# A change to a kernel

A Trainium2 kernel in raw Bass. Each change is traced through the code before it is run; then its result is given, and at the end why.

## The inputs

From the reference program:

~~~python
D_MODEL = 2048
BATCH = 1
SEQ = 256
DEPTH = 4
GRID_W = 64
CTX_LEN = 256
N_MIXERS = 3
EPS = 1e-6
F_GROUPS = 4
M_HEADS = 8
M_DQK = D_MODEL // (2 * M_HEADS)
M_DV = D_MODEL // M_HEADS
M_QK = M_HEADS * M_DQK
M_V = M_HEADS * M_DV
M_CHUNK = 64
M_IN = 2 * M_QK + 3 * M_V + 4 * M_HEADS
A_HEADS = 16
A_KV = 4
A_HD = 128
A_GROUP = A_HEADS // A_KV
A_Q = A_HEADS * A_HD
A_KVW = A_KV * A_HD
A_IN = 2 * A_Q + 2 * A_KVW
A_BLOCK = 128
A_ROT_AXIS = A_HD // 2
ROPE_THETA = 10000.0
N_FNET = (DEPTH + 2) // 3
N_MLSTM = (DEPTH + 1) // 3
N_ATTN = DEPTH // 3
DEPTH_2 = 1
N_HEADS = 16
HEAD_DIM = 64
N_KV = 4
HEADS_PER_KV = N_HEADS // N_KV
ATTN_WIDTH = N_HEADS * HEAD_DIM
KV_WIDTH = N_KV * HEAD_DIM
N_NSA_BRANCHES = 3
CMP_BLOCK = 32
CMP_STRIDE = 16
CMP_HIDDEN = 4 * HEAD_DIM
SEL_BLOCK = 64
N_SEL = 16
N_FORCED_LOCAL = 2
WINDOW = 512
Q_CHUNK = 32
FORCE_BONUS = 1e4
NEG_INF = -1e30
ROPE_THETA_2 = 500000.0
ROPE_DIM = HEAD_DIM // 4
HEAD_OUT_WIDTH = D_MODEL // N_HEADS
def setup_inputs(seed=0):
    out = dict(first_inputs(seed))
    for name, value in second_inputs(seed + 1).items():
        if name != "x":
            out[name + "_2"] = value
    return out
def setup_inputs(seed=0):
    import zlib
    import numpy as np
    out = dict(_drawn_inputs(seed))
    spreads = {}
    factors = {'norm_g': 3.314,
     'mlstm_hn': 8.0,
     'attn_qn': 8.0,
     'attn_kn': 8.0,
     'q_norm_g_2': 8.0,
     'k_norm_cmp_g_2': 8.0,
     'k_norm_slc_g_2': 8.0,
     'k_norm_swa_g_2': 8.0,
     'cmp_pos_emb_k_2': 8.0,
     'cmp_pos_emb_v_2': 6.128,
     'b_router_group_2': 8.0,
     'b_router_expert_2': 5.835}
    for name, (base, spread) in spreads.items():
        noise = np.random.default_rng([zlib.crc32(name.encode()), seed]).standard_normal(out[name].shape)
        drawn = base * np.exp(spread * noise) if base else spread * noise
        out[name] = __import__('jax').numpy.asarray(drawn.astype(out[name].dtype))
    for name, factor in factors.items():
        out[name] = (out[name] * factor).astype(out[name].dtype)
    return out
~~~

## The kernel

This version passes the check below. Parts that the changes do not touch are left out, as marked.

~~~python
import itertools
import numpy as np
import concourse.bass as bass
from concourse import mybir
from contextlib import ExitStack
F32 = mybir.dt.float32
I32 = mybir.dt.int32
F32R = mybir.dt.float32r
BF16 = mybir.dt.bfloat16
ALU = mybir.AluOpType
ACT = mybir.ActivationFunctionType
AX = mybir.AxisListType.X
# ... lines 13 to 25 left out
GC = GP // 4
# ... lines 27 to 32 left out
    def up(self, sig, *names):
        sig.n += sig.step
        for name in names:
            self.now.setdefault(name, []).append((sig.sem, sig.n))
        return sig.sem, sig.step
    def at(self, *names):
        return [t for name in names for t in self.known[name]] if self.known else []
# ... lines 40 to 47 left out
    def wait_ge(self, *tokens):
        for group in tokens:
            for sem, value in group:
                if value > self.seen.get(id(sem), 0):
                    self.seen[id(sem)] = value
                    self.engine.wait_ge(sem, value)
# ... lines 54 to 61 left out
def _program(nc, I, out, stack):
# ... lines 63 to 83 left out
    ADAB = sb("ADAB", [128, 4, 48])
# ... lines 85 to 88 left out
    SML = sb("SML", [128, 640])
# ... lines 90 to 96 left out
    mm_done, hi_done, act_done = sig("mm_done"), sig("hi_done"), sig("act_done")
# ... lines 98 to 112 left out
    L = Ledger()
    place = {}
# ... lines 115 to 125 left out
        at = [0]
# ... lines 127 to 129 left out
            ap = AR[:, at[0] - size:at[0]]
            return ap.rearrange(shape, **kw) if shape else ap
        return carve
    cv = carver()
    F_Z = [*(cv(512) for _ in range(4)), *(AR[:, NAR - 1536 + 512 * i:NAR - 1024 + 512 * i] for i in range(2))]
    F_TMP = [cv(512) for _ in range(2)]
    F_SD = [cv(516, "p (c s n) -> p c s n", c=2, s=2) for _ in range(2)]
    F_Q = [cv(258, "p (s n) -> p s n", s=2) for _ in range(2)]
    F_CT = AR[:, 6668:7180].rearrange("p (c n) -> p c n", c=2)
    cv = carver()
    M_QK = [cv(1024, "p (a n) -> p a n", a=2) for _ in range(2)]
    M_V = cv(4 * 257, "p (t n) -> p t n", t=4)
    M_O = cv(1024, "p (t n) -> p t n", t=4)
    M_HH = cv(1024, "p (t n) -> p t n", t=4)
    M_P = [cv(1536) for _ in range(2)]
    M_E2 = cv(512)
    M_IG, M_LF = M_P[0][:, 0:512], M_P[0][:, 512:1024]
    M_C, M_ONE = M_CS[0:104, 0:512], M_CS[0:104, 512:552]
    M_CU, M_MX, M_E1 = M_P[0][:, 1024:1536], M_P[1][:, 0:512], M_P[1][:, 512:1024]
    M_ACOL = SML[:, 0:160].rearrange("p (t r) -> p t r", t=4)
    M_ECOL = SML[:, 160:320].rearrange("p (t r) -> p t r", t=4)
# ... lines 151 to 156 stand in the diff
    cv(2048)
    A_KH, A_KL = (ARR[:, at:at + 2048].rearrange("p (g n) -> p g n", g=4) for at in (2048, 8192))
    A_QH, A_QL = (ARR[:, at:at + 512].rearrange("p (h n) -> p h n", h=2) for at in (10240, 10752))
    A_PM = [cv(1024, "p (t n) -> p t n", t=2) for _ in range(2)]
    A_PT = [cv(1024, "p (s n) -> p s n", s=4) for _ in range(2)]
    A_RAW = A_PM[1].rearrange("p t n -> p (t n)")
    A_TAB = A_PM[0].rearrange("p t n -> p (t n)")
    A_COS, A_SIN = (A_RAW[:, 256 * i:256 * i + 256].rearrange("p (t n) -> p t n", t=2) for i in range(2))
    A_GAIN = [A_RAW[:, 512 + 128 * i:640 + 128 * i].rearrange("p (t n) -> p t n", t=1) for i in range(4)]
    A_CQ, A_SQ = (SML[:, 256 * i:256 * i + 256].rearrange("p (t n) -> p t n", t=2) for i in range(2))
    A_CK, A_SK = (A_TAB[:, 256 * i:256 * i + 256].rearrange("p (t n) -> p t n", t=2) for i in range(2))
    A_TK = A_TAB[:, 512:1024]
    A_KN = [A_PT[i // 2].rearrange("p s n -> p (s n)")[:, 512 * (i % 2):512 * (i % 2) + 512] for i in range(4)]
    A_Z = [[YT[:, 2 * i + tb, 0:256] for tb in range(2)] for i in range(2)]
    A_QR = [[YT[:, 4 + 2 * i + tb, 0:256] for tb in range(2)] for i in range(2)]
    A_TQ = [YT[:, 8 + tb, 0:256] for tb in range(2)]
    A_Y = [YT[:, 10 + i, 0:256] for i in range(2)]
    A_QS = [SML[:, 512 + 4 * i:516 + 4 * i] for i in range(2)]
    A_ST = [[SML[:, 520 + 8 * i + 4 * tb:524 + 8 * i + 4 * tb] for tb in range(2)] for i in range(2)]
    A_KS = SML[:, 536:552]
    A_JUNK = [SQR[i // 4][:, 128 * (i % 4):128 * (i % 4) + 128] for i in range(8)]
# ... lines 178 to 199 left out
    N_KC, N_VC = SML[:, 0:60], SML[:, 60:316].rearrange("p (g d) -> p g d", g=4)
    N_KN, N_PSC = SML[:, 316:320], SML[:, 320:336]
    N_GT = SML[:, 336:432].rearrange("p (t n) -> p t n", t=2)
    N_ST = [SML[:, 432 + 16 * i:448 + 16 * i] for i in range(8)]
# ... lines 204 to 212 left out
    N_SS = [SML[:, 496 + 16 * u:512 + 16 * u] for u in range(3)]
    N_GR = SML[:, 60:252]
# ... lines 215 to 224 left out
    GN = SML[:, 592:640]
    GE, GG = SML[:, 560:576], SML[:, 576:592]
# ... lines 227 to 231 left out
    E_RT, E_R, E_R2 = SML[:, 8:10], SML[:, 10:12], SML[:, 12:14]
    E_LA, E_LB = (M_CS[:, a:a + 12].rearrange("p (t n k) -> p t n k", t=2, n=3) for a in (288, 300))
    E_ORD = SML[:, 96:112].bitcast(I32)
    E_LT = SML[:, 128:168].rearrange("p (t n) -> p t n", t=2)
    E_C = SML[:, 168:521]
    E_RB, E_IDX4, E_IDX16, E_J, E_E32 = E_C[:, 0:20], E_C[:, 20:24], E_C[:, 24:40], E_C[:, 40:56], E_C[:, 56:72]
    E_D480, E_T32, E_BEFORE, E_TOK = E_C[:, 72:88], E_C[:, 88:95], E_C[:, 95:351], E_C[:, 351:353]
    E_SL = SML[:, 521:545].rearrange("p (b n) -> p b n", b=8)
# ... lines 240 to 263 left out
    def tile_of(u, j):
        return landing(u, slice(j, j + 1)).rearrange("p j a n -> p (j a) n" if u == 2 else "p j n -> p (j n)")
# ... lines 266 to 277 left out
        at = 256 * (1 - half) + 32 * (j % 8)
# ... lines 279 to 319 left out
    c2 = SML[:, 0:32]
    S2Q = AR[:, 8204:8718]
    S2 = S2Q[:, 2:514].rearrange("p (k n) -> p k n", n=32)[:, :, 0:2]
    SEL = SML[:, 64:68]
# ... lines 324 to 329 left out
        at = sum(map(len, LATER.values()))
# ... lines 331 to 363 left out
    def tensor_program(e):
# ... lines 365 to 396 left out
        def three(ps, job, wh, wl, c, cols, last=15):
# ... lines 398 to 439 left out
        def first_piece(tag, c0, banks, weight, block, ready, last):
            for c in (c0, c0 + 1):
                for m, ps in enumerate(banks):
                    w.wait_ge(L.at(*ready(c, m)))
                    for part in (0, 1):
                        e.matmul(ps, *weight(part, c - c0, m, block(HH_, c, m)), start=c == 0 and part == 0, stop=False)
            for c in (c0, c0 + 1):
                w.wait_ge(L.at(("h", tag, c)))
                for m, ps in enumerate(banks):
                    i = e.matmul(ps, *weight(0, c - c0, m, block(HL_, c, m)), start=False, stop=c == last)
            return i
        def kproject(tag, jobs, sources, cols, ready="h", between=()):
# ... lines 452 to 454 left out
            def columns(q, s, ms):
# ... lines 456 to 458 left out
                for m in ms:
                    if q == 0:
                        banks.append(acc(jobs[m]))
                    n = slice(128 * m, 128 * m + 128)
# ... lines 463 to 468 left out
            if tag == 2:
                pieces = weights(("out4",), [sources[n] for n in range(8)])
                for q in range(2):
                    columns(q, pieces[q], (0, 1))
                for q, s in enumerate(pieces):
                    columns(q, s, (2, 3) if q < 2 else (0, 1, 2, 3))
# ... lines 475 to 477 left out
            for q, s in enumerate(weights(("first", tag), [sources[n] for n in range(8)])):
# ... lines 479 to 491 left out
                for m in range(0 if q else 4, 4):
                    n = slice(128 * m, 128 * m + 128)
# ... lines 494 to 500 left out
        def tproject(job, sources, tag, cols, bank_of=acc, between=()):
# ... lines 502 to 504 left out
            for q, piece in enumerate([p for src in sources for p in halves(src)]):
# ... lines 506 to 513 left out
                for tb, ps in () if early else zip(tbs, banks):
                    t = slice(128 * tb, 128 * tb + 128)
# ... lines 516 to 555 left out
        def half_sums(tag, part, b):
            ps = bank(b, ("stat", tag, part))
            blocks = [slice(256 * part + 128 * i, 256 * part + 128 * i + 128) for i in range(2)]
# ... lines 559 to 639 left out
        def across(j):
            lg = [place[("lg", tb)] if j else bank(4 + tb, ("lg", tb)) for tb in range(2)]
            w.wait_ge(L.at(("x", "nsa", j), "r_wg"))
            for tb in range(2):
                t = slice(256 + 128 * tb, 384 + 128 * tb)
# ... lines 645 to 648 left out
        def turn_x(j, tx):
            for tb in range(2):
                t = slice(256 + 128 * tb, 384 + 128 * tb)
# ... lines 652 to 685 left out
        def halved(ps, s, tag, g, tb, ks):
            wh, wl = (part_of(W, s).rearrange("p (k n) -> p k n", n=256) for W in (WH, WL))
            w.wait_ge(L.at(("lo", s)))
            t = slice(128 * tb, 128 * tb + 128)
# ... lines 690 to 696 left out
        def first_gates():
# ... lines 698 to 709 left out
            def chunk(c, then={}):
# ... lines 711 to 713 left out
                for k, ps in enumerate(gates):
                    b = slice(128 * k, 128 * k + 128)
# ... lines 716 to 844 left out
        def mlstm():
# ... lines 846 to 855 left out
            ps = acc(("gt",))
# ... lines 857 to 862 left out
            i.then_inc(*L.up(mm_done, ("full", ("gt",))))
            for h in range(8):
# ... lines 865 to 868 left out
                for d in range(2):
                    ps = bank(4 + d, ("cb", h, d))
                    row = 32 * d + h
                    w.wait_ge(L.at("m_c"))
                    e.matmul(ps[:], M_ONE[:, row:row + 1].to_broadcast([104, 128]), M_C, start=True,
                             stop=True).then_inc(*L.up(mm_done, ("full", ("cb", h, d))))
                for k in range(4):
                    c0 = 0 if k < 2 else 256
                    ps = bank(6 + k % 2, ("S", h, k))
                    w.wait_ge(L.at(("qe", h), ("ke", h)))
                    e.matmul(ps[:, 0:512 - c0], qk[:, 1, 128 * k:128 * k + 128], qk[:, 0, c0:512], start=True,
                             stop=True).then_inc(*L.up(mm_done, ("full", ("S", h, k)), ("qk_used", h)))
# ... lines 881 to 888 left out
                for tb in range(4):
                    for d in range(2):
                        ps = bank(4 + (2 * tb + d) % 4, ("pv", h, tb, d))
                        ks = M_KEYS[tb][d]
                        for m, k in enumerate(ks):
                            c = M_PC[k] + 128 * tb - (0 if k < 2 else 256)
                            w.wait_ge(L.at(("p", h, k, d), ("ve", h), ("one", "v")))
                            i = e.matmul(ps[:, 0:257], M_P[d][:, c:c + 128], M_V[:, k, :], start=m == 0,
                                         stop=m == len(ks) - 1)
                        i.then_inc(*L.up(mm_done, ("full", ("pv", h, tb, d)), ("p_used", h), ("v_used", h)))
# ... lines 899 to 909 left out
        def attn():
# ... lines 911 to 924 left out
            def scores(h):
                j = h // 2
                w.wait_ge(L.at(("aql", j), ("akl", h // 4)))
                for tb in range(2):
                    ps = wrk(("as", h, tb))
                    t, g = slice(128 * tb, 128 * tb + 128), h // 4
# ... lines 931 to 943 left out
            def values(h):
                g = slice(128 * (h // 4), 128 * (h // 4) + 128)
                ps = wrk(("ao", h))
                w.wait_ge(L.at(("pt", h), ("av", "e")))
                for tb in range(2):
                    t = slice(128 * tb, 128 * tb + 128)
# ... lines 950 to 983 left out
                def at():
                    turn_keys(g)
                    turn_keys(g + 1)
# ... lines 987 to 993 left out
        def nsa():
# ... lines 995 to 1080 left out
            fill = N_FILL()
            def go(n):
                for _ in range(n):
                    if fill:
                        kind, *x = fill.pop(0)
# ... lines 1086 to 1176 left out
        def moe():
# ... lines 1178 to 1196 left out
            def late(half):
                ps = bank(7, ("e_late", half))
                w.wait_ge(L.at("e_late"))
                for b in range(4 * half, 4 * half + 4):
                    s = slice(128 * b, 128 * b + 128)
# ... lines 1202 to 1329 left out
    def scalar_program(e):
# ... lines 1331 to 1359 left out
        def root(tag, n):
# ... lines 1361 to 1364 left out
            e.activation(RT[:, 0:n // 128], ps[:, 0:n // 128], ACT.Sqrt, bias=EPSC[:], scale=1.0 / 2048).then_inc(
                *L.up(act_done, ("root", tag), *([] if tag == 3 else [("free", ("stat", tag))])))
            if tag == 3:
                e.activation(RT[:, 2:4], ps[:, 2:4], ACT.Sqrt, bias=EPSS[:], scale=1.0 / 2048).then_inc(
                    *L.up(act_done, ("root", tag), ("free", ("stat", tag))))
        def half_root(tag, part):
            w.wait_ge(L.at(("full", ("stat", tag, part)), ("table", tag)))
            e.activation(RT[:, 2 * part:2 * part + 2], place[("stat", tag, part)][:, 0:2], ACT.Sqrt, bias=EPSC[:],
# ... lines 1373 to 1381 left out
        def shifted(tag, j, i, cols, free):
# ... lines 1383 to 1387 left out
            e.activation(HH_[:, j, a:b], mo, ACT.Identity, bias=sh, scale=1.0).then_inc(
                *L.up(act_done, ("hh", tag, m)))
            if on_pool(cols, j, v):
                w.wait_ge(L.last(act_done))
                e.activation(mo, mo, ACT.Identity, bias=sh, scale=1.0).then_inc(*L.up(act_done, ("mo2", tag, m)))
        def split_norm(tag, before):
            def high(j, part):
                shifted(tag, j, part, ALL, [("full", ("out", before, 15, part))])
            def last_square(part, ready):
                w.wait_ge(L.at(("sum", before, 13), ready))
                t = slice(256 * part, 256 * part + 256)
# ... lines 1399 to 1420 left out
        def first_norm():
# ... lines 1422 to 1427 left out
            for u in range(8):
# ... lines 1429 to 1434 left out
                for j in (2 * u, 2 * u + 1):
# ... lines 1436 to 1441 left out
                    for i, ((a, b), v) in enumerate(segments(ALL)):
                        w.wait_ge(L.at(("mo", 0, 2 * j + i), mod(0, 0, j)))
                        e.activation(HH_[:, j, a:b], MOR[(2 * j + i) % 4], ACT.Identity, bias=MOD[:, 0, j, v:v + 1],
# ... lines 1445 to 1473 left out
        def outproject(tag, sq, free):
            w.wait_ge(L.at(*free))
            lag = 1
            for n in range(NB + lag):
# ... lines 1478 to 1491 left out
                if tag == "nsa" and n == NB:
                    w.wait_ge(L.at(("full", ("stat", "nsa"))), L.last(act_done))
                    e.activation(E_RT, place[("stat", "nsa")][:, 0:2], ACT.Sqrt, bias=EPSC[:], scale=1.0 / 2048).then_inc(
# ... lines 1495 to 1526 left out
        e.activation(SML[:, 32:64], c2, ACT.Tanh, scale=0.5).then_inc(*L.up(act_done, "tc2"))
        w.wait_ge(L.at("const"))
        e.activation(SML[:, 68:69], EPSC[:], ACT.Sqrt, scale=1.0).then_inc(*L.up(act_done))
# ... lines 1530 to 1538 left out
        def fnet(tag, before, jj, cols, free):
# ... lines 1540 to 1588 left out
            if tag == 3:
                w.wait_ge(L.at("ge2"))
                e.activation(GE, GE, ACT.Sqrt, bias=EPSC[:], scale=1.0).then_inc(*L.up(act_done, "ge"))
# ... lines 1592 to 1595 left out
        def mlstm():
            split_norm(1, 0)
            along(("first", 1))
            r = slice(0, 40)
            ps = place[("m_g",)]
            w.wait_ge(L.at(("full", ("m_g",)), "mlstm"))
            e.activation(M_IG[r], ps[0:40, :], ACT.Identity, bias=M_GB[0:40], scale=1.0).then_inc(
                *L.up(act_done, "m_ig"))
            e.activation(M_LF[r], ps[64:104, :], ACT.Identity, bias=M_GB[64:104], scale=1.0).then_inc(
# ... lines 1605 to 1608 left out
            e.activation(M_E1[r], M_E1[r], ACT.Exp, scale=-1.0).then_inc(*L.up(act_done))
            w.wait_ge(L.last(act_done))
            e.activation(M_E1[r], M_E1[r], ACT.Ln, bias=ONE[r, 0:1], scale=1.0).then_inc(*L.up(act_done, "m_ln"))
# ... lines 1612 to 1624 left out
                    *L.up(act_done, ("ke", h), ("free", ("k", h))))
            def vo(h):
                along(("vo", h))
                w.wait_ge(L.at(("full", ("vo", h))))
                if h:
                    w.wait_ge(L.at(("o_used", h - 1)))
                for tb in range(4):
                    e.activation(M_O[:, tb, :], place[("vo", h, tb)][:, 256:512], ACT.Tanh, scale=0.5).then_inc(
                        *L.up(act_done, ("oe", h), ("oe", h, tb), ("free", ("vo", h, tb))))
            def z_(n):
                if n:
                    along(("z", n))
                if n == 15:
                    for m in range(4):
                        split_y(1, m, ALL, [("full", ("z", 15))])
                gate(("z", n), 512, M_E2, [("ysq", 7)] if n == 15 else [("gated", 1, n - 1)] if n % 2 else
                     [("ysq", n // 2 - 1)] if n else [])
            q_(0)
            k_(0)
            z_(0)
            cut_to(plan[("vo", 0)][0] + 6)
# ... lines 1646 to 1657 stand in the diff
                        z_(2 * h)
                    elif k == 1 and h < 7:
                        z_(2 * h + 1)
                    elif k == 2 and h < 7:
                        q_(h + 1)
                    elif k == 3 and h < 7:
                        k_(h + 1)
                if h:
                    w.wait_ge(L.at(("hh_used", h - 1)))
                for tb in range(4):
                    w.wait_ge(L.at(("pvs", h, tb, 0)))
                    e.activation(M_HH[:, tb, :], place[("pv", h, tb, 0)][:, 0:256], ACT.Copy,
                                 scale=M_ST[2 * tb % 4][:, 0:1]).then_inc(
                        *L.up(act_done, ("pvx", h, tb), ("free", ("pv", h, tb, 0))))
                s = M_ST[h % 4]
                w.wait_ge(L.at(("yo", h), ("gated", 1, 2 * h + 1 if h < 7 else 14)))
                for tb in range(4):
                    if tb >= 2:
                        w.wait_ge(L.last(act_done))
                    e.activation(M_E2[:, 256 * (tb % 2):256 * (tb % 2) + 256], M_HH[:, tb, :], ACT.Square, scale=1.0,
                                 accum_out=s[:, 4 + tb:5 + tb]).then_inc(*L.up(act_done, ("ysq", h)))
                w.wait_ge(L.last(act_done))
                e.activation(s[:, 8:12], s[:, 4:8], ACT.Sqrt, bias=EPSC[:], scale=1.0 / 256).then_inc(
# ... lines 1681 to 1692 left out
        def attn():
# ... lines 1694 to 1709 left out
            e.activation(A_KS, A_KS, ACT.Sqrt, bias=EPSC[:], scale=1.0 / 128).then_inc(*L.up(act_done, "ks"))
# ... lines 1711 to 1735 left out
            def root_of(j):
                w.wait_ge(L.at(("qsum", j)))
                e.activation(A_QS[j % 2], A_QS[j % 2], ACT.Sqrt, bias=EPSQ[:], scale=1.0).then_inc(
# ... lines 1739 to 1745 left out
            def exponentials(h):
                if h >= 2:
                    w.wait_ge(L.at(("pm_used", h - 2)))
                for tb in range(2):
# ... lines 1750 to 1752 left out
                    e.activation(A_PM[h % 2][:, tb, :], place[("as", h, tb)][:], ACT.Exp, bias=s[:, 1:2],
                                 scale=A_QS[h // 2 % 2][:, n:n + 1], accum_out=s[:, 2:3]).then_inc(
                        *L.up(act_done, ("ax", h, tb), ("free", ("as", h, tb))))
            def turned(h):
# ... lines 1757 to 1759 left out
                e.activation(A_PT[h % 2][:, 2:4, :], place[("at", h, 1)].rearrange("p (s n) -> p s n", s=2), ACT.Copy,
                             scale=1.0).then_inc(*L.up(act_done, ("pt", h), ("free", ("at", h, 1))))
# ... lines 1762 to 1826 left out
        def nsa():
# ... lines 1828 to 1833 left out
            def rope_root(job, n=256):
                w.wait_ge(L.at(("full", ("r1", *job))))
                e.activation(N_RQ[:, 0:n], place[("r1", *job)][:, 0:n], ACT.Sqrt, bias=EPSC[:],
# ... lines 1837 to 1843 left out
            def roots(u):
                w.wait_ge(L.at(("ss", u, 0), ("ss", u, 1)))
                e.activation(N_SS[u], N_SS[u], ACT.Sqrt, bias=EPSC[:], scale=1.0 / 64).then_inc(
# ... lines 1847 to 1925 left out
            fill = N_FILL()
            def go(n):
                for _ in range(n):
                    if fill:
                        kind, *x = fill.pop(0)
# ... lines 1931 to 1938 left out
            e.activation(SML[0:15, 60:316], place[("vc2",)][0:15, 0:256], ACT.Copy, scale=0.5).then_inc(
                *L.up(act_done, "n_vc", ("free", ("vc2",))))
            for tb in range(2):
                go(2)
                w.wait_ge(L.at(("cmx", tb)))
                e.activation(N_CMP[:, tb, :], N_CMP[:, tb, :], ACT.Exp, scale=ISC).then_inc(
                    *L.up(act_done, ("cme", tb)))
            def exponentials(p):
                for i in range(2):
                    h = 2 * p + i
                    for tb in range(2):
# ... lines 1950 to 1953 left out
                        for br in range(2):
                            e.activation(P[:, br, :], P[:, br, :], ACT.Exp, bias=s[:, 2 + br:3 + br], scale=ISC,
# ... lines 1956 to 1981 left out
        def moe():
# ... lines 1983 to 1989 left out
            def first_exp():
                for tb in range(2):
                    w.wait_ge(L.at("e_log"))
                    e.activation(E_S[:, 80 + 4 * tb:84 + 4 * tb], E_LT[:, tb, 0:4], ACT.Exp, bias=E_S[:, 88 + tb:89 + tb],
                                 scale=1.0, accum_out=E_S[:, 90 + tb:91 + tb]).then_inc(*L.up(act_done, "e_exp"))
                e.activation(E_S[:, 92:94], E_S[:, 94:96], ACT.Exp, scale=1.0).then_inc(*L.up(act_done, "e_exp"))
# ... lines 1996 to 2059 left out
    def vector_program(e):
# ... lines 2061 to 2066 left out
        def tt(o, a, b, op, *names):
            e.tensor_tensor(o, a, b, op).then_inc(*done(*names))
        def ts(o, a, s1, s2, op0, op1, *names):
            e.tensor_scalar(o, a, s1, s2, op0, op1).then_inc(*done(*names))
# ... lines 2071 to 2074 left out
        def copy(o, a, *names):
            e.tensor_copy(o, a).then_inc(*done(*names))
# ... lines 2077 to 2092 left out
        def ada_block(l, b, sides=(0, 1)):
            for half in sides:
                a = ada[0]
                ada[0] += 1
                k = slice(1024 * half, 1024 * half + 1024)
# ... lines 2098 to 2115 left out
        def ada_finish(l, part, b0, b1):
            p = slice(16 * part + b0, 16 * part + b1)
# ... lines 2118 to 2147 left out
        def mod_of(c):
            l, g = divmod(c, N1)
            turned = place[("adt", c)][:, 0:GP].rearrange("p (b j) -> p b j", j=4)
            bias = lambda b: ADAB[:, l, b].rearrange("p (b a) -> p b a", a=1).to_broadcast([128, GC, 2])
            p, q = slice(GC * g, GC * g + GC), slice(16 + GC * g, 16 + GC * g + GC)
            w.wait_ge(L.at(("full", ("adt", c))))
            tt(MOD[:, l, q, :], turned[:, :, 2:4], bias(q), ALU.add)
            tt(MOD[:, l, p, :], turned[:, :, 0:2], bias(p), ALU.add, ("mod", l, 0, g), ("free", ("adt", c)))
# ... lines 2156 to 2174 left out
        def first_norm():
# ... lines 2176 to 2182 left out
            for u in range(8):
# ... lines 2184 to 2206 left out
                if u == 1:
                    w.wait_ge(L.at(("full", ("sc", 1, 2))))
                    copy(SCB[:, 1, 1024:1536], place[("sc", 1, 2)][:], ("scb", 1, 2), ("free", ("sc", 1, 2)))
# ... lines 2210 to 2256 left out
        def last_half(tag):
            job, t = ("out", tag, 15, 1), slice(256, 512)
# ... lines 2259 to 2263 left out
        def split_norm(tag, before):
            settle(tag, 1)
            late = []
            def scale(j, part):
                m, t = 2 * j + part, slice(256 * part, 256 * part + 256)
# ... lines 2269 to 2275 left out
            def low():
                j, part = late.pop(0)
                m, t = 2 * j + part, slice(256 * part, 256 * part + 256)
# ... lines 2279 to 2313 left out
        def square_sum(tag, n):
            w.wait_ge(L.at(("sq", tag, n)), L.last(dve_done))
            r, x = (RS, SQR[n % 2]) if tag in ("x0", 0, 1, 3) else (RA, SQR[n % 2][:, 0:256])
            if n == 0:
                copy(r, x, ("sum", tag, n))
# ... lines 2319 to 2323 left out
        def outproject(tag, cols):
# ... lines 2325 to 2327 left out
            for n in range(NB):
# ... lines 2329 to 2370 left out
                if tag == "nsa" and n == 12:
                    w.wait_ge(L.at("moe"))
                    copy(E_ONE, ONE[:])
                    copy(E_UPP, JUNK[:, 640:768], "moe_r")
# ... lines 2375 to 2392 left out
        stt(SML[:, 32:64], SML[:, 32:64], 1.0, c2, ALU.add, ALU.mult)
        w.wait_ge(L.last(dve_done), L.at("const"))
        scaled(S2, SML[:, 32:64].rearrange("p (k v) -> p k v", v=2), 0.5, ALU.mult, "s2")
        for n in range(NB - 1):
            square_sum("x0", n)
        for v, q in ((0, 0), (0, 2), (1, 0)):
            w.wait_ge(L.at(("full", ("sc", v, q))))
            copy(SCB[:, v, 512 * q:512 * q + 512], place[("sc", v, q)][:], ("scb", v, q), ("free", ("sc", v, q)))
# ... lines 2401 to 2489 left out
        def mlstm():
# ... lines 2491 to 2495 left out
            r = slice(0, 40)
# ... lines 2497 to 2500 left out
            copy(M_ONE[r], IDN[r, 0:40])
            copy(M_ONE[64:104], IDN[r, 0:40])
# ... lines 2503 to 2525 left out
            copy(M_C[r], M_E1[r])
# ... lines 2527 to 2533 left out
                    bg(2 if n else 0)
                else:
                    for m in range(4):
                        split_y(1, m, ALL)
                gate(("z", n), YT[:, n, :], M_E2, ("gated", 1, n))
                if n == 15:
                    for m in range(4, 9):
                        split_y(1, m, ALL)
            def vo(h):
                along(("vo", h))
                w.wait_ge(L.at(("full", ("vo", h))))
                if h:
                    w.wait_ge(L.at(("v_used", h - 1)))
                for tb in range(4):
                    w.wait_ge(L.at(("oe", h, tb)))
                    copy(M_V[:, tb, 0:256], place[("vo", h, tb)][:, 0:256], ("ve", h), ("free", ("vo", h, tb)))
            def along_vo(h, first):
                for q in range(first, 8):
                    cut_to(plan[("vo", h)][0] + q + NP)
                    bg(2 if q in (2, 5) and h else 1)
            z_(0)
# ... lines 2555 to 2578 stand in the diff
                        z_(2 * h + 1)
                    elif k == 2 and h < 7:
                        along(("q", h + 1))
                        bg(2)
                    elif k == 3 and h < 7:
                        along(("k", h + 1))
                for tb in range(4):
                    for d in range(2):
                        ps = place[("pv", h, tb, d)]
                        s = M_ST[(2 * tb + d) % 4][:, 0:1]
                        w.wait_ge(L.at(("full", ("pv", h, tb, d))))
                        stt(s, ps[:, 256:257], -1.0, M_ECOL[:, tb, 32 * d + h:32 * d + h + 1], ALU.mult, ALU.max)
                        w.wait_ge(L.last(dve_done))
                        tt(s, ps[:, 256:257], s, ALU.max)
                        w.wait_ge(L.last(dve_done))
                        recip(s, s, ("pvs", h, tb, d))
                        if d:
                            w.wait_ge(L.last(dve_done), L.at(("pvx", h, tb)))
                            stt(M_HH[:, tb, :], ps[:, 0:256], s, M_HH[:, tb, :], ALU.mult, ALU.add,
                                ("free", ("pv", h, tb, d)))
                w.wait_ge(L.last(dve_done), L.at(("oe2", h)))
# ... lines 2600 to 2619 left out
        def attn():
# ... lines 2621 to 2637 left out
            for q in range(8):
                cut_to(s0 + q + NP)
                if q == 0:
                    for tb in range(4):
                        copy(A_VT[:, tb, :], place[("av", tb)][:], ("av", "e"), ("free", ("av", tb)))
# ... lines 2643 to 2697 left out
            def turned(h):
# ... lines 2699 to 2705 left out
                copy(A_PT[h % 2][:, 0:2, :], place[("at", h, 0)].rearrange("p (s n) -> p s n", s=2), ("pt", h),
                     ("free", ("at", h, 0)))
            def values(h):
# ... lines 2709 to 2711 left out
                for tb in range(2):
                    t = slice(128 * tb, 128 * tb + 128)
# ... lines 2714 to 2805 left out
        def nsa():
# ... lines 2807 to 2812 left out
            def angles():
                w.wait_ge(L.at("pos", "nsa_c"))
                copy(N_PF, N_PI)
# ... lines 2816 to 2822 left out
                copy(N_KF, N_KI)
# ... lines 2824 to 2827 left out
                ts(N_RR, N_RR, PI_F, -PI_F, ALU.min, ALU.max, "rr")
            def tables():
                w.wait_ge(L.at("sin", "cos"))
                c, s = (x[:, 0:32].rearrange("p (t n) -> p t n", t=2) for x in (N_COS, N_SIN))
                copy(N_TC[:, 0, :, :], c)
                scaled(N_TC[:, 1, :, 0:8], s[:, :, 0:8], -1.0, ALU.mult)
                copy(N_TC[:, 1, :, 8:16], s[:, :, 8:16])
                for g in range(4):
                    copy(N_CC[0][:, g, :], N_COS[:, 32:47])
                    copy(N_CC[1][:, g, :], N_SIN[:, 32:47], "ccs")
            def by_64(ap):
                return ap.rearrange("p (h n) -> p h n", n=64)
            def sums(u, job):
                if u:
                    w.wait_ge(L.at(("qn_used", u - 1)))
                for tb in range(2):
# ... lines 2844 to 2849 left out
                    else:
                        for br in range(2):
                            gain = N_GR[:, 64 + 64 * br:128 + 64 * br].rearrange("p (a n) -> p a n", a=1)
                            b = slice(256 * br, 256 * br + 256)
# ... lines 2854 to 2873 left out
            def turned_heads(u):
                w.wait_ge(L.at(("full", ("nq", u, 1))))
                copy(N_QB[:, 4 * u + 2:4 * u + 4, :], place[("nq", u, 1)].rearrange("p (n t) -> p n t", n=2), ("qb", u),
                     ("free", ("nq", u, 1)))
            def strides(i):
                w.wait_ge(L.at("w2", ("xst", "fin"), ("t2", i)))
                for u in range(2):
                    for g in range(4):
                        copy(N_MV[i][:, 8 * u:8 * u + 8, 15 * g:15 * g + 15].rearrange("p r n -> p n r"),
                             N_KD[i][:, g, :].rearrange("p (m r) -> p m r", r=16)[:, u:u + 15, 0:16:2],
                             ("mv", i))
                copy(N_MV[i][:, :, 60:61], N_POS[:, i, :].rearrange("p (j a) -> p j a", a=1), ("mv", i))
# ... lines 2886 to 2898 left out
            for i, name in enumerate(("n_kc", "n_vc")):
                for b in range(2):
                    w.wait_ge(L.at(("full", (name, b))))
                    copy(N_KR[i][:, b, :], place[(name, b)][:, 0:256], ("kr", i), ("free", (name, b)))
            s0 = plan[("n_q", 0)][0]
            for q in range(8):
# ... lines 2905 to 2907 left out
                elif q == 3:
                    w.wait_ge(L.at("rabs"))
                    ts(N_KF, N_KF, -1.0, float(np.pi / 2), ALU.mult, ALU.add, "rcos")
# ... lines 2911 to 2952 left out
            for q in range(8):
# ... lines 2954 to 2961 left out
                elif q == 7:
                    hidden_out(1, 1)
                    w.wait_ge(L.at(("full", ("nk", 1)), ("t2", 1)))
                    copy(N_KR[1], place[("nk", 1)].rearrange("p (g t) -> p g t", g=2), ("kr", 3),
# ... lines 2966 to 2968 left out
            for tb in range(2):
                copy(N_VV[:, tb, :], place[("n_v", 2 + tb)][:], ("n_v", "e"), ("free", ("n_v", 2 + tb)))
# ... lines 2971 to 2973 left out
            ts(g48, g48, 0.5, 0.5, ALU.mult, ALU.add, "gsig")
# ... lines 2975 to 2983 left out
            def pool_in(n):
# ... lines 2985 to 2988 left out
                copy(u, ps[:, 256:512])
# ... lines 2990 to 2995 left out
            fill = N_FILL()
            def go(n):
                for _ in range(n):
                    if fill:
                        kind, *x = fill.pop(0)
# ... lines 3001 to 3011 left out
            copy(SML[:, 336:432], place[("gtr",)][:, 0:96], ("free", ("gtr",)))
# ... lines 3013 to 3036 left out
            def join(heads):
                pooled = sum(1 for kind, *x in N_FILL()[:len(N_FILL()) - len(fill)] if kind == "out")
# ... lines 3039 to 3077 left out
            def pair_out(p):
                w.wait_ge(L.at(("full", ("no", p)), *([("ot_used", p - 1)] if p else [])))
                copy(N_OT, place[("no", p)][:, 0:256], ("ot", p), ("free", ("no", p)))
# ... lines 3081 to 3086 left out
            for p in range(8):
                for i in range(2):
# ... lines 3089 to 3091 left out
                    copy(T[:, 2, :], B[:, 0:256], ("npt", h), ("free", ("nb", h)))
                    copy(T[0:15, 3, :], B[0:15, 256:512], ("npt", h), ("free", ("nb", h)))
# ... lines 3094 to 3122 left out
        def moe():
# ... lines 3124 to 3153 left out
            ts(off, group, 1e30, -1e30, ALU.mult, ALU.add)
# ... lines 3155 to 3205 left out
            copy(E_ORD, order_in, "ord")
# ... lines 3207 to 3214 left out
            for half, s in ((0, slot_of), (1, slot_on)):
                n = slice(512 * half, 512 * half + 512)
# ... lines 3217 to 3232 left out
            def late_1():
# ... lines 3234 to 3245 left out
                copy(mixed[:, :, 2], E_TOK)
# ... lines 3247 to 3250 left out
                copy(E_LA[:, :, :, 0], mixed)
                then()
                copy(E_LB[:, :, 1, 0], apart)
# ... lines 3254 to 3256 left out
            def scales(half):
                w.wait_ge(L.at(("full", ("e_late", half))))
                b = slice(4 * half, 4 * half + 4)
# ... lines 3260 to 3268 left out
            def copies(u, which):
                for j in which:
# ... lines 3271 to 3277 left out
                    copy(out, source, ("e_dyn", u, j), ("e_copied", u))
# ... lines 3279 to 3284 left out
            def hidden_in(half):
                w.wait_ge(L.at(("full", ("e_ht", half, 1))))
                copy(E_HT[:, 1, 512 * half:512 * half + 512], place[("e_ht", half, 1)][:], ("e_hs", half), ("free", ("e_ht", half, 1)))
# ... lines 3288 to 3296 left out
            def add_last(u):
# ... lines 3298 to 3301 left out
                else:
                    copy(E_SUM, place[("e_last", u)][:], *names)
# ... lines 3304 to 3343 left out
    def gpsimd_program(e):
# ... lines 3345 to 3357 left out
                        *done(("h", tag, j), ("hm", tag, m)))
        load("ident", (IDN[:], "ident"))
        e.memset(S2Q, 0.0).then_inc(*done("const"))
        e.memset(ONE[:], 1.0).then_inc(*done("const"))
        e.memset(EPSC[:], EPS).then_inc(*done("const"))
        e.memset(EPSS[:], EPS * EPS).then_inc(*done("const"))
        e.memset(EPSQ[:], 128 * EPS).then_inc(*done("const"))
        load("first", (ADAB[:], "ada_b"), (NG[:], "norm_g"), (SEL, "sel"))
        e.memset(MSK[:], 1.0).then_inc(*done())
        w.wait_ge(L.last(pool_done))
        e.memset(MSK[0:1, :], 0.0).then_inc(*done())
        w.wait_ge(L.last(pool_done))
        e.tensor_scalar(NMSK[:], MSK[:], -1.0, 0.0, ALU.mult, ALU.add).then_inc(*done("const"))
        w.wait_ge(L.at(("adap_used", 15)))
        load("gains", (GN, "gains"))
        load("ct0", (F_CT, "dft_t"))
        load("mlstm", (M_GB, "m_bg"), (M_HN, "m_hn"))
        def mlstm():
            modnorm(1, ALL)
            def vo(h):
                w.wait_ge(L.at(("oe", h)))
# ... lines 3379 to 3391 stand in the diff
                    vo(h + 1)
        def attn():
            w.wait_ge(L.at(("x", 1, 15)))
            load("attn", (A_RAW[:, 0:256], "cos1"), (A_RAW[:, 256:512], "sin1"), (A_RAW[:, 512:1024], "qkn"))
            modnorm(2, ALL)
        def gainnorm(tag, dst):
            for j in range(1, NB, 2):
                w.wait_ge(L.at(("hh", tag, j)))
                hi, lo = dst(j)
                e.tensor_tensor(lo, MOR[j % 4], hi, ALU.subtract).then_inc(*done(("h", tag, j), ("hm", tag, j)))
        def nsa():
            w.wait_ge(L.at(("full", ("out", 3, 15)), ("x", 3, 15)))
            load("masks", (MC[:, 3072:3552], "cm_add"), (MC[:, 3552:4032], "cm_mul"), (MC[:, 2048:3072], "cnt"),
                 (JUNK[:, 0:768], "masks"))
            load("pos", (N_PI, "positions"))
            load("nsa_c", (N_CST[:, 0:273], "nsa_c"), (N_KN, "nsa_kn"), (N_PSC, "pool_s"), (N_GR, "nsa_gr"))
            load("w2", (N_W2, "w2"), (N_POS, "pos"))
            gainnorm("nsa", lambda j: (HHF[:, j, 256:512], HL_[:, j, 256:512]))
            w.wait_ge(*(L.at(("h", "nsa", j)) for j in range(NB)))
            for i in range(2):
                w.wait_ge(L.at(("kr", i)))
                for par in range(2):
                    p = slice(64 * par, 64 * par + 64)
# ... lines 3415 to 3463 left out
    def sync_program(e):
        w = Once(e)
        at = [plan["split"][plan["first"][3]], 0]
        passed = set()
        def load_expert(u, i):
            w.wait_ge(L.at(*dead_before(u)))
            source = I["e_w"][8 * u + i]
            if u == 2:
                k = slice(4 * (i % 4), 4 * (i % 4) + 4)
                place, source = E_XS[:, i // 4, k, 256:512], source.rearrange("p (j n) -> p j n", n=256)
            else:
                place, source = landing(u, slice(2 * i, 2 * i + 2)), source.rearrange("p (j n) -> p j n", n=512)
# ... lines 3476 to 3507 left out
        for kind, *x in plan["sp"]:
# ... lines 3509 to 3518 left out
            elif kind == "rows":
                q = slice(512 * x[0], 512 * x[0] + 512)
# ... lines 3521 to 3660 left out
    full = np.zeros((128, 128))
# ... lines 3662 to 3670 left out
def layout(x, c, ctx, c_ctx, ada_w, ada_b, norm_g, fnet_w_gate, fnet_w_out, mlstm_w_in,
# ... lines 3672 to 3711 left out
    for at, src in ((0, 0), (64, 8), (32, 16), (96, 24)):
# ... lines 3713 to 3731 left out
    at = [0]
# ... lines 3733 to 3767 left out
    gu = np.concatenate([w_expert_gate_2[0], w_expert_up_2[0]], 2).reshape(8, 2, 16, 128, 512).transpose(2, 0, 3, 1, 4).copy()
# ... lines 3769 to 3784 left out
~~~

## The check

Each version is built for the chip and then run in the instruction-level simulator with its race detector on. The run must end, and the outputs must be finite and agree with the reference within bounds. A version can fail by a data race, a semaphore race, a deadlock, NaN or inf, wrong values, a read of memory that it has not written, or a refusal by the build. The simulator fills memory that was never written with NaN and refuses most reads of bytes that still belong to an earlier tile.

## Change 1, to the kernel above

~~~diff
--- before.py
+++ after.py
@@ -151,6 +151,13 @@
     M_GB, M_HN = SML[:, 320:321], SML[:, 321:337]
     M_ST = [SML[:, 340 + 16 * i:356 + 16 * i] for i in range(4)]
     M_PC = [0, 512, 1024, 1280]
+    M_BLOCKS = {(0, 0): [(0, 512)], (0, 1): [(0, 128), (256, 512)], (1, 0): [(128, 512)], (1, 1): [(0, 512)],
+                (2, 0): [(256, 512)], (2, 1): [(256, 384)], (3, 0): [(384, 512)], (3, 1): [(256, 512)]}
+    M_REST = {(0, 0): [(128, 512)], (0, 1): [(256, 512)], (1, 0): [(256, 512)], (1, 1): [(0, 128), (256, 512)],
+              (2, 0): [(384, 512)], (2, 1): [], (3, 0): [], (3, 1): [(256, 384)]}
+    def m_at(k, a, b):
+        at = M_PC[k] - (0 if k < 2 else 256)
+        return slice(at + a, at + b)
     M_KEYS = {0: ([0], [0, 1]), 1: ([0, 1], [1]), 2: ([0, 1, 2], [0, 1, 2, 3]), 3: ([0, 1, 2, 3], [0, 1, 3])}
     cv = carver()
     A_VT = cv(2048, "p (t n) -> p t n", t=4)
@@ -1646,12 +1653,27 @@
             w.wait_ge(L.at("m_c", "m_a"))
             e.activation(M_MX[r], M_MX[r], ACT.Exp, scale=-1.0).then_inc(*L.up(act_done, "m_e"))
             vo(0)
+            w.wait_ge(L.at("columns"))
             for h in range(8):
+                if h:
+                    w.wait_ge(L.at(("p_used", h - 1)))
+                for d in range(2):
+                    ps, free = place[("cb", h, d)], ("free", ("cb", h, d))
+                    w.wait_ge(L.at(("full", ("cb", h, d))))
+                    for k in range(4):
+                        t = slice(128 * k, 128 * k + 128)
+                        e.activation(M_P[d][:, m_at(k, t.start, t.stop)], ps[:, t], ACT.Identity,
+                                     bias=M_ACOL[:, k, 32 * d + h:32 * d + h + 1], scale=1.0).then_inc(
+                            *L.up(act_done, ("pt", h, k, d), free))
+                    for k in range(4):
+                        for a, b in M_REST[k, d]:
+                            e.activation(M_P[d][:, m_at(k, a, b)], ps[:, a:b], ACT.Exp,
+                                         bias=M_ACOL[:, k, 32 * d + h:32 * d + h + 1], scale=1.0).then_inc(
+                                *L.up(act_done, ("pe", h, k, d), free))
                 for k in range(4):
-                    n = 512 if k < 2 else 256
                     for d in range(2):
-                        p = M_P[d][:, M_PC[k]:M_PC[k] + n]
-                        w.wait_ge(L.at(("pt", h, k, d)))
+                        p = M_P[d][:, m_at(k, 128 * k, 128 * k + 128)]
+                        w.wait_ge(L.at(("pa", h, k, d)))
                         e.activation(p, p, ACT.Exp, scale=1.0).then_inc(*L.up(act_done, ("pe", h, k, d)))
                 for k in range(4):
                     if k == 0 and h:
@@ -2555,24 +2577,16 @@
             along_vo(0, 3)
             vo(0)
             w.wait_ge(L.at(("full", ("gt",))))
-            copy(SML[:, 0:320], place[("gt",)][:, 0:320], ("free", ("gt",)))
+            copy(SML[:, 0:320], place[("gt",)][:, 0:320], "columns", ("free", ("gt",)))
             w.wait_ge(L.last(dve_done))
             for h in range(8):
-                w.wait_ge(L.at(*(("full", ("cb", h, d)) for d in range(2))))
-                if h:
-                    w.wait_ge(L.at(("p_used", h - 1)))
                 for k in range(4):
                     c0 = 0 if k < 2 else 256
                     for d in range(2):
-                        p = M_P[d][:, M_PC[k]:M_PC[k] + 512 - c0]
-                        ts(p, place[("cb", h, d)][:, c0:512], M_ACOL[:, k, 32 * d + h:32 * d + h + 1], 0.0,
-                           ALU.add, ALU.min, ("pt", h, k, d), *([("free", ("cb", h, d))] if k == 3 else []))
-                for k in range(4):
-                    for d in range(2):
-                        c0 = 0 if k < 2 else 256
-                        p = M_P[d][:, M_PC[k]:M_PC[k] + 512 - c0]
-                        w.wait_ge(L.at(("pa", h, k, d), ("full", ("S", h, k))))
-                        tt(p, p, place[("S", h, k)][:, 0:512 - c0], ALU.mult, ("p", h, k, d), ("free", ("S", h, k)))
+                        w.wait_ge(L.at(("pe", h, k, d), ("full", ("S", h, k))))
+                        for a, b in M_BLOCKS[k, d]:
+                            p = M_P[d][:, m_at(k, a, b)]
+                            tt(p, p, place[("S", h, k)][:, a - c0:b - c0], ALU.mult, ("p", h, k, d), ("free", ("S", h, k)))
                     if k == 0 and h:
                         z_(2 * h)
                     elif k == 1 and h < 7:
@@ -3379,13 +3393,12 @@
                 e.tensor_scalar(M_O[:], M_O[:], 0.5, 0.5, ALU.mult, ALU.add).then_inc(*done(("oe2", h)))
             vo(0)
             for h in range(8):
-                for k in range(4):
-                    g0 = 128 * k - (0 if k < 2 else 256)
-                    for d in range(2):
-                        pd = M_P[d][:, M_PC[k] + g0:M_PC[k] + g0 + 128]
+                for d in range(2):
+                    for k in range(4):
+                        pd = M_P[d][:, m_at(k, 128 * k, 128 * k + 128)]
                         sg = 1 if d == 0 else -1
-                        w.wait_ge(L.at(("pe", h, k, d)))
-                        e.affine_select(out=pd, in_=pd, compare_op=ALU.is_ge, fill=0.0, base=0,
+                        w.wait_ge(L.at(("pt", h, k, d)))
+                        e.affine_select(out=pd, in_=pd, compare_op=ALU.is_ge, fill=-3e38, base=0,
                                         pattern=[[sg, 128]], channel_multiplier=-sg).then_inc(
                             *done(("pa", h, k, d)))
                 if h < 7:
~~~

### Trace

1. The hunks, in order.
 - Setup: adds `M_BLOCKS`, `M_REST` and `m_at`, which index `M_P[d]`, 1536 columns each.
 - Scalar: waits on "columns", then per head on `p_used`. It reads the `cb` banks 4 and 5, writes diagonal blocks as Identity (`pt`) and `M_REST` as Exp (`pe`), then does Exp on the diagonals after `pa`.
 - Vector: names the `SML[:, 0:320]` copy "columns", drops the add/min and the `cb` and `p_used` waits, and multiplies by `M_BLOCKS` after `pe`.
 - GpSimd: loop order becomes d, k; it waits on `pt`; the fill is -3e38.

2. Do the tables cover what PE reads? `M_KEYS` for d=0 gives key block 0 to tb 0..3, block 1 to tb 1..3, block 2 to tb 2, 3, and block 3 to tb 3. Those are (0,512), (128,512), (256,512), (384,512), exactly `M_BLOCKS[k, 0]`. For d=1, block 0 serves tb 0, 2, 3: (0,128) and (256,512). Block 1 serves all four. Block 2 serves tb 2 only: (256,384). Block 3 serves tb 2, 3: (256,512). All match.

3. Is `M_REST` equal to `M_BLOCKS` less the diagonal? (0,0) loses 0:128, leaving (128,512). (0,1) leaves (256,512). (1,0) leaves (256,512). (1,1) leaves (0,128) and (256,512). (2,0) leaves (384,512). (2,1) and (3,0) leave nothing. (3,1) loses 384:512, leaving (256,384). Every multiplied column is therefore written first by Scalar in the same head. Stale columns, such as 384:512 for (2,1), are never an operand.

4. Addresses. `m_at(2, 256, 384)` is 1024-256+256 = 1024 to 1152. `m_at(3, 384, 512)` is 1280-256+384 = 1408 to 1536, the end of the buffer. PE reads `M_PC[k] + 128*tb - 256` for k=3, tb=3, which is 1408. The S slice is `a - c0:b - c0`; for (3,0) it is 128:256 of a 256-wide score. These agree.

5. Does losing `min(…, 0)` let Exp overflow? The clamp mattered where a key is not causal for a query, since the running maximum need not include it. Whole non-causal blocks are now skipped. On a diagonal the sum stays finite through Identity, and affine_select replaces the non-causal part by -3e38, inside fp32 range, before Exp. The result is 0, and 0 times a finite score is 0, as the old fill gave. Causal entries should be at most 0 up to rounding if `M_C` carries minus the running maximum. The lines that form it are partly left out, but a clamp active on causal entries would have altered weights in the passing version. No printed line points to overflow. The select pattern and sign are unchanged, and each start is the same 128-column square.

6. Who writes the bias before Scalar reads it? `M_ACOL` is `SML[:, 0:160]`, written by the copy now named "columns" after full `gt`. Scalar has `w.wait_ge(L.at("columns"))` before the head loop. The column index 32*d+h reaches at most 39, within 40. A [128,1] fp32 bias and a PSUM input are legal for ScalarE.

7. At h=0, `M_P` overlays `M_IG`, `M_LF`, `M_CU`, `M_MX` and `M_E1`. Could Scalar overwrite them while still read? The PE turns end at `full gt`, which Vector awaited before the copy. Vector's own scans and `copy(M_C[r], M_E1[r])` come earlier on its in-order queue with the counted `dve_done`. The "columns" wait covers both.

8. At h=1, may the new `M_P` writes meet the previous pv matmuls? Scalar waits on `("p_used", 0)`, raised by every pv, up to the last of them. Vector lost its own `p_used` wait, but its first product waits on `pe(1,0,0)`, raised after Scalar passed `p_used`. GpSimd is ordered likewise through `pt`. At h=7 the chain is the same.

9. Within a head: diagonal Identity raises `pt`, GpSimd waits on it and raises `pa`, Scalar waits on that and raises `pe`. REST columns are disjoint from the diagonal, so Scalar's Exp beside GpSimd's select shares no bytes. `pe` is now raised by several Exps, all on `act_done` and the diagonal one last, so Vector's wait for the last covers both the REST and the diagonal Exp. (2,1) and (3,0) have one token only, which suffices.

10. PSUM. Banks 4 and 5 hold `cb`; the next users are pv(h, 0, d). Each of Scalar's reads raises `("free", ("cb", h, d))`, the Exp reads included, and Vector no longer reads them. The S banks 6 and 7 are read by Vector alone, with a free token on each block product. `bank` is not printed in full; the free names keep their form, so no same-bank collision appears.

11. Could it deadlock? Scalar at h needs `cb(h)`, which needs banks 4 and 5 freed by `pvx` and Vector's final products of h-1. Scalar issued `pvx` in the previous iteration, and Vector's products need nothing later from Scalar. Scalar then needs `pa`; GpSimd needs `pt` for d=0 then d=1, all issued before Scalar's first `pa` wait, so the swapped order closes. GpSimd's `vo(h + 1)` waits on `oe`. Scalar's matching call lies in left-out lines; it has to come before Scalar's own `pa` wait of the next head. At h=0 "columns" needs `oe(0)`, and `vo(0)` precedes the wait.

12. Are names reused? `("pt", h, k, d)` differs from attention's `("pt", h)`. "columns" appears as no other ledger name in the printed lines. Later overwriting of `SML` for attention has a new reader, Scalar, to respect. Vector waits at h=7 on `pvx`, issued after all bias reads; the writer itself is left out.

13. Forecast: no fault follows. The riskiest new access is Scalar's write over the gate buffers and its `M_ACOL` read at h=0, closed by `w.wait_ge(L.at("columns"))`; later heads are closed by `p_used`. The remaining doubt is the clamp's removal and the left-out lines.

Verdict before the run: it passes the check (chance of passing: 84 in 100).

### Result

The version passed the check. It also gave the right result on a Trainium2 chip.

## Why change 1 passed

A near version produced NaN or inf:

~~~text
NonfiniteError: dt.float32@PS5_set:[[512, 128], [1, 512]]_acted has 430 nonfinite elements, 0.6561279296875%
~~~

From that version to this one:

~~~diff
--- before.py
+++ after.py
@@ -152,4 +152,11 @@
     M_ST = [SML[:, 340 + 16 * i:356 + 16 * i] for i in range(4)]
     M_PC = [0, 512, 1024, 1280]
+    M_BLOCKS = {(0, 0): [(0, 512)], (0, 1): [(0, 128), (256, 512)], (1, 0): [(128, 512)], (1, 1): [(0, 512)],
+                (2, 0): [(256, 512)], (2, 1): [(256, 384)], (3, 0): [(384, 512)], (3, 1): [(256, 512)]}
+    M_REST = {(0, 0): [(128, 512)], (0, 1): [(256, 512)], (1, 0): [(256, 512)], (1, 1): [(0, 128), (256, 512)],
+              (2, 0): [(384, 512)], (2, 1): [], (3, 0): [], (3, 1): [(256, 384)]}
+    def m_at(k, a, b):
+        at = M_PC[k] - (0 if k < 2 else 256)
+        return slice(at + a, at + b)
     M_KEYS = {0: ([0], [0, 1]), 1: ([0, 1], [1]), 2: ([0, 1, 2], [0, 1, 2, 3]), 3: ([0, 1, 2, 3], [0, 1, 3])}
     cv = carver()
@@ -1651,11 +1658,22 @@
                 if h:
                     w.wait_ge(L.at(("p_used", h - 1)))
+                for d in range(2):
+                    ps, free = place[("cb", h, d)], ("free", ("cb", h, d))
+                    w.wait_ge(L.at(("full", ("cb", h, d))))
+                    for k in range(4):
+                        t = slice(128 * k, 128 * k + 128)
+                        e.activation(M_P[d][:, m_at(k, t.start, t.stop)], ps[:, t], ACT.Identity,
+                                     bias=M_ACOL[:, k, 32 * d + h:32 * d + h + 1], scale=1.0).then_inc(
+                            *L.up(act_done, ("pt", h, k, d), free))
+                    for k in range(4):
+                        for a, b in M_REST[k, d]:
+                            e.activation(M_P[d][:, m_at(k, a, b)], ps[:, a:b], ACT.Exp,
+                                         bias=M_ACOL[:, k, 32 * d + h:32 * d + h + 1], scale=1.0).then_inc(
+                                *L.up(act_done, ("pe", h, k, d), free))
                 for k in range(4):
-                    c0 = 0 if k < 2 else 256
                     for d in range(2):
-                        w.wait_ge(L.at(("full", ("cb", h, d))))
-                        e.activation(M_P[d][:, M_PC[k]:M_PC[k] + 512 - c0], place[("cb", h, d)][:, c0:512], ACT.Exp,
-                                     bias=M_ACOL[:, k, 32 * d + h:32 * d + h + 1], scale=1.0).then_inc(
-                            *L.up(act_done, ("pe", h, k, d), *([("free", ("cb", h, d))] if k == 3 else [])))
+                        p = M_P[d][:, m_at(k, 128 * k, 128 * k + 128)]
+                        w.wait_ge(L.at(("pa", h, k, d)))
+                        e.activation(p, p, ACT.Exp, scale=1.0).then_inc(*L.up(act_done, ("pe", h, k, d)))
                 for k in range(4):
                     if k == 0 and h:
@@ -2564,9 +2582,10 @@
             for h in range(8):
                 for k in range(4):
+                    c0 = 0 if k < 2 else 256
                     for d in range(2):
-                        c0 = 0 if k < 2 else 256
-                        p = M_P[d][:, M_PC[k]:M_PC[k] + 512 - c0]
-                        w.wait_ge(L.at(("pa", h, k, d), ("full", ("S", h, k))))
-                        tt(p, p, place[("S", h, k)][:, 0:512 - c0], ALU.mult, ("p", h, k, d), ("free", ("S", h, k)))
+                        w.wait_ge(L.at(("pe", h, k, d), ("full", ("S", h, k))))
+                        for a, b in M_BLOCKS[k, d]:
+                            p = M_P[d][:, m_at(k, a, b)]
+                            tt(p, p, place[("S", h, k)][:, a - c0:b - c0], ALU.mult, ("p", h, k, d), ("free", ("S", h, k)))
                     if k == 0 and h:
                         z_(2 * h)
@@ -3375,11 +3394,10 @@
             vo(0)
             for h in range(8):
-                for k in range(4):
-                    g0 = 128 * k - (0 if k < 2 else 256)
-                    for d in range(2):
-                        pd = M_P[d][:, M_PC[k] + g0:M_PC[k] + g0 + 128]
+                for d in range(2):
+                    for k in range(4):
+                        pd = M_P[d][:, m_at(k, 128 * k, 128 * k + 128)]
                         sg = 1 if d == 0 else -1
-                        w.wait_ge(L.at(("pe", h, k, d)))
-                        e.affine_select(out=pd, in_=pd, compare_op=ALU.is_ge, fill=0.0, base=0,
+                        w.wait_ge(L.at(("pt", h, k, d)))
+                        e.affine_select(out=pd, in_=pd, compare_op=ALU.is_ge, fill=-3e38, base=0,
                                         pattern=[[sg, 128]], channel_multiplier=-sg).then_inc(
                             *done(("pa", h, k, d)))
~~~

Removing the clamp `ALU.add, ALU.min` could have broken the kernel. It capped every exponent at 0, even where a key is not causal for a query and the query's maximum need not bound it.

The change keeps Exp away from such entries. Off the diagonal, Exp covers only the ranges of `M_REST`. On the diagonal, Identity writes the sums, `affine_select` fills the non-causal part with `fill=-3e38`, and Exp runs only after `w.wait_ge(L.at(("pa", h, k, d)))`, giving 0. `M_BLOCKS` matches what `M_KEYS` lets the matmuls read.

The near version applied Exp straight to `place[("cb", h, d)][:, c0:512]`, with no clamp, and zeroed the diagonal's non-causal part afterwards with `fill=0.0`. Its message names `PS5_set` over 128 by 512, and 430 of 65536 elements is 0.656%. Bank `4 + d` is 5 for d=1, so this is likely the result of a 512-wide Exp for d=1, with k 0 or 1. The head is not shown. A later zero fill comes too late for the check on the activation's result, and it never reached the non-causal blocks off the diagonal.

The deciding rule comes from the code and the message: entries whose exponent nothing bounds must be masked or skipped before Exp.

The trace in hindsight. The forecast was right. Step 5 decided it: non-causal blocks are skipped and the diagonal is filled with -3e38 before Exp. Steps 2 to 4 support it; their ranges and addresses, 1024 to 1152 and 1408 to 1536, recount correctly. Step 5 rested on left-out lines for the claim that causal sums stay near or below 0; the finite, right result shows only that no such sum overflows Exp or spoils the outputs for these inputs. Step 10 leaned on the unprinted `bank`, step 11 on Scalar's unprinted call for the next head, and step 12 on the later writer of `SML`; the passing run reported no fault at any of them.

To carry over. When a clamp before an exponential is removed, list every element that Exp still touches and check that each is causal or already filled with a large negative value; a zero fill after Exp does not stop the overflow.
